# A change to a kernel

A Trainium2 kernel in Tile. Each change is traced through the code before it is run; then its result is given, and at the end why.

## The inputs

From the reference program:

~~~python
D_MODEL = 1024
BATCH = 1
SEQ = 1024
DEPTH = 2
HEAD_DIM = 64
N_MIXERS = 2
A_Q_HEADS = 16
A_KV_HEADS = 4
A_HALF_WINDOW = 128
B_GROUPS = ((128, 1), (512, 4), (2048, 16))
B_Q_HEADS = 8
B_KV_HEADS = 2
D_FF = -(-8 * D_MODEL // (3 * 256)) * 256
A_QKV = (A_Q_HEADS + 2 * A_KV_HEADS) * HEAD_DIM
B_QKV = len(B_GROUPS) * (B_Q_HEADS + 2 * B_KV_HEADS) * HEAD_DIM
A_OUT = A_Q_HEADS * HEAD_DIM
B_OUT = B_Q_HEADS * HEAD_DIM
N_A_LAYERS = (DEPTH + 1) // 2
N_B_LAYERS = DEPTH // 2
RMS_EPS = 1e-6
NEG = -1e30
kernel_name = "hybrid_window_dilated_alibi_encoder"
_drawn_inputs = setup_inputs
def setup_inputs(seed: int = 0) -> dict:
    key = jax.random.key(seed)
    ks = jax.random.split(key, 16)
    D = D_MODEL
    nrm = lambda k, shape, scale: jax.random.normal(k, shape, jnp.float32) * scale
    return {
        "x": nrm(ks[0], (BATCH, SEQ, D), 1.0),
        "c": nrm(ks[1], (BATCH, D), 1.0),
        "ada_w": nrm(ks[2], (DEPTH, D, 6 * D), 0.5 * D ** -0.5),
        "ada_b": nrm(ks[3], (DEPTH, 6 * D), 0.1),
        "norm_mix": 1.0 + nrm(ks[4], (DEPTH, D), 0.05),
        "norm_ffn": 1.0 + nrm(ks[5], (DEPTH, D), 0.05),
        "ffn_w_in": nrm(ks[6], (DEPTH, D, 2 * D_FF), D ** -0.5),
        "ffn_w_out": nrm(ks[7], (DEPTH, D_FF, D), D_FF ** -0.5),
        "a_w_in": nrm(ks[8], (N_A_LAYERS, D, A_QKV), D ** -0.5),
        "a_w_out": nrm(ks[9], (N_A_LAYERS, A_OUT, D), A_OUT ** -0.5),
        "a_sink": nrm(ks[10], (N_A_LAYERS, A_Q_HEADS), 0.5),
        "b_w_in": nrm(ks[11], (N_B_LAYERS, D, B_QKV), D ** -0.5),
        "b_w_out": nrm(ks[12], (N_B_LAYERS, B_OUT, D), B_OUT ** -0.5),
        "final_norm": 1.0 + nrm(ks[13], (D,), 0.05),
    }
def setup_inputs(seed=0):
    import zlib
    import numpy as np
    out = dict(_drawn_inputs(seed))
    spreads = {}
    factors = {'norm_mix': 5.23, 'a_sink': 64.0}
    for name, (base, spread) in spreads.items():
        noise = np.random.default_rng([zlib.crc32(name.encode()), seed]).standard_normal(out[name].shape)
        drawn = base * np.exp(spread * noise) if base else spread * noise
        out[name] = jnp.asarray(drawn.astype(out[name].dtype))
    for name, factor in factors.items():
        out[name] = (out[name] * factor).astype(out[name].dtype)
    return out
~~~

## The kernel

This version passes the check below. Parts that the changes do not touch are left out, as marked.

~~~python
from collections import deque
from contextlib import ExitStack
import concourse.bass as bass
import concourse.tile as tile
from concourse import mybir
F = mybir.dt.float32
R = mybir.dt.float32r
I32 = mybir.dt.int32
AF = mybir.ActivationFunctionType
ALU = mybir.AluOpType
AX = mybir.AxisListType
P = 128
D = 1024
KT = D // P
T = 1024
HT = 512
# ... lines 17 to 19 left out
NEG = -1e30
SLOPE_A = [2.0 ** (-8.0 * k / 16) for k in range(1, 17)]
SLOPE_B = [2.0 ** (-8.0 * k / 24) for k in range(1, 25)]
C_ID, C_SEL, C_W = 0, 128, 160
DIST = {"a": (0, 384), 0: (384, 256), 1: (640, 384), 2: (1024, 128)}
DIST_W = 1152
V_NM, V_NF, V_FN, V_C, V_AB = 0, 16, 32, 40, 48
# ... lines 27 to 43 stand in the diff
FFN_T2, FFN_SQ = 3, 2
LATER = (0, 0, 200, 0)
WAITS = (0, 2, 2, 1)
FIRST_D = tuple((d, 1) for d in range(8))
N_MAX = max(n for _, n in FIRST_D)
def f32(ap):
    return ap.bitcast(F)
def halves(t):
    return slice(t * HT, (t + 1) * HT)
def head_rows(par):
    return slice(64 * par, 64 * par + 64), slice(64 - 64 * par, 128 - 64 * par)
def run(steps):
    for _ in steps:
        pass
class Trunk:
    def __init__(self, ctx, tc, a, out, layers=(0, 1)):
# ... lines 60 to 62 left out
        self.plan, self.ready = deque(), deque()
        self.ada_pe = False
    def sb(self, name):
        return self.tc.tile_pool(name=name, bufs=1, reuse_waits="tile")
    def psum(self, name):
        return self.tc.tile_pool(name=name, bufs=1, space=bass.MemoryType.PSUM, reuse_waits="tile")
    def setup(self):
        nc, ctx, a = self.nc, self.ctx, self.a
        self.const = ctx.enter_context(self.sb("const"))
        self.main = ctx.enter_context(self.sb("main"))
        self.psn = ctx.enter_context(self.psum("psn"))
        self.banks = deque([(self.psn, "d", 2)])
        self.wslots = deque([(self.main, 2)])
        self.norm_bank = self.bank
        self.dram = ctx.enter_context(self.tc.tile_pool(name="dram", bufs=1, space=bass.MemoryType.DRAM))
# ... lines 78 to 89 left out
    def setup_late(self):
# ... lines 91 to 93 left out
        nc.gpsimd.tensor_scalar(self.sink[:, 1], self.sink[:, 0], -1.0, None, op0=ALU.mult)
    def ada_columns(self, layer, acc, tr, pool, cols):
        nc = self.nc
        n = acc.shape[1] // P
        nc.vector.transpose(tr, acc)
        red = pool.tile([P, 4 * n], F, name="ada_r", tag="ada_r", bufs=2)
        nc.vector.tensor_reduce(red, tr.rearrange("p (b j) -> p b j", j=32), axis=AX.X, op=ALU.add)
# ... lines 101 to 105 left out
        bias = self.vec[:, V_AB + 48 * layer:V_AB + 48 * layer + 48]
        nc.vector.tensor_tensor(self.mod[:, layer, cols], ps[:, 0:n], bias[:, cols], op=ALU.add)
    def ada_gain(self, layer, j, k0, k1):
        off = (V_NF if j else V_NM) + 8 * layer
        self.nc.vector.scalar_tensor_tensor(self.gain[:, layer, j, k0:k1], self.mod[:, layer, 24 * j + 8 + k0:24 * j + 8 + k1], 1.0,
                                            self.vec[:, off + k0:off + k1], op0=ALU.add, op1=ALU.mult)
    def ada_steps(self, layer, chunks, pool, bufs=2, abufs=1):
        nc = self.nc
        rest = iter(())
        for c in chunks:
            acc = pool.tile([P, D], F, name="ada_acc", tag="ada_acc", bufs=abufs)
            for k in range(KT):
# ... lines 118 to 120 left out
                if k == 0:
                    nc.vector.tensor_scalar(acc, w, s, None, op0=ALU.mult)
                else:
                    nc.vector.scalar_tensor_tensor(acc, w, s, acc, op0=ALU.mult, op1=ALU.add)
# ... lines 125 to 162 left out
    def weight(self, *key):
        while len(self.ready) < len(self.wslots) and self.plan:
# ... lines 165 to 170 left out
    def square(self, x, k, ssq, pool):
# ... lines 172 to 174 left out
        else:
# ... lines 176 to 178 left out
            self.summed = nc.vector.tensor_tensor(ssq, ssq, sq, op=ALU.add).ins
    def rms(self, ssq, pool, last=False, eng=None):
# ... lines 181 to 186 left out
        nc.scalar.activation(v, ps[:, 0:4], AF.Copy, bias=EPS, scale=1.0 / D)
        e = eng or nc.gpsimd
        e.tensor_scalar(y.bitcast(I32), v.bitcast(I32), -0.5, float(0x5F3759DF), op0=ALU.mult, op1=ALU.add)
        for _ in range(3):
            e.tensor_tensor(t, y, y, op=ALU.mult)
            if eng is nc.vector:
                e.scalar_tensor_tensor(t, t, -0.5, v, op0=ALU.mult, op1=ALU.mult)
                e.scalar_tensor_tensor(y, t, 1.5, y, op0=ALU.add, op1=ALU.mult)
            else:
                e.tensor_tensor(t, t, v, op=ALU.mult)
                e.tensor_scalar(t, t, -0.5, 1.5, op0=ALU.mult, op1=ALU.add)
                e.tensor_tensor(y, y, t, op=ALU.mult)
        dg = pool.tile([P, HT], F, name="dg", tag="t2", bufs=self.t2)
        for j in range(4):
# ... lines 201 to 203 left out
            else:
                nc.vector.tensor_scalar(dj, self.ident, y[:, j:j + 1], None, op0=ALU.mult)
# ... lines 206 to 208 left out
    def htile(self, shape, dtype=R):
        return self.main.tile([P] + shape, dtype, name="h", tag="h", bufs=8)
    def modulate(self, x, k, rb, layer, j, pool, h):
# ... lines 212 to 214 left out
        nc.vector.scalar_tensor_tensor(t, x, self.gain[:, layer, j, k:k + 1], rb, op0=ALU.mult, op1=ALU.mult)
        nc.scalar.activation(h[0], t, AF.Identity, bias=sh)
        nc.vector.scalar_tensor_tensor(h[1], t, sh, f32(h[0]), op0=ALU.add, op1=ALU.subtract)
# ... lines 218 to 223 left out
    def norm_half(self, xs, ssq, layer, j, pool, later=0):
# ... lines 225 to 234 left out
        mm(ps, lhsT=w[1], rhs=x[0], start=False, stop=last)
    def project_steps(self, ps, w, h, n=KT):
        wv = w.rearrange("p s (k f) -> p s k f", f=P)
        for k in range(n):
            if k:
                yield
# ... lines 241 to 248 stand in the diff
            self.fill_step()
    def weave(self, unit, first, second):
        got = None
        gens = deque(g for g in (second, first) if g is not None)
        n = 0
        while gens:
# ... lines 255 to 262 left out
            self.tick(unit + min(n / 9, 1))
        self.tick(unit + 1)
        return got
    def tick(self, at):
        u0, n0 = self.due[0]
        for u, n in self.due[1:]:
            if at <= u:
# ... lines 270 to 276 stand in the diff
        with ExitStack() as es:
            if len(self.marks) > self.look:
                es.enter_context(self.tc.issue_after(self.marks[-1 - self.look]))
            try:
                next(self.fill[0])
            except StopIteration:
                self.fill.popleft()
    def project_rows(self, ps, w, h, c):
        ws = [(v[:, 0, k], v[:, 1, k]) for v in w for k in range(v.shape[2])]
        for k in range(KT):
            self.acc3(ps, (h[k][0][:, c], h[k][1][:, c]), ws[k], k == 0, k == KT - 1)
    def residual(self, x, ps, layer, c, d):
        self.nc.vector.scalar_tensor_tensor(x, ps, self.mod[:, layer, c * 8 + d:c * 8 + d + 1], x, op0=ALU.mult, op1=ALU.add)
    def ffn_begin(self, layer, name, n_act, order):
        self.layer, self.n_act = layer, n_act
        self.fes = ExitStack()
        pools = {n: self.fes.enter_context(self.sb(n + "_" + name)) for n in order.split()}
        self.pool, praw, self.pact, self.pact2, self.paux, px0, self.pwo, px1 = (pools[n] for n in ("t2", "raw", "act", "act2", "aux", "x0", "wo", "x1"))
        self.psf = self.fes.enter_context(self.psum("psf_" + name))
        self.t2, self.sq = FFN_T2, ("sq", FFN_SQ)
        self.raw = deque([(self.main, 1), (praw, 1)])
        self.wslots = deque([(self.main, 2)])
        self.banks = deque([(self.psf, "d", 6)])
        self.norm_bank = lambda: self.psn.tile([P, HT], F, name="ps_d", tag="d", bufs=2)
# ... lines 301 to 304 left out
    def ffn_more(self):
        self.wslots = deque([(self.main, 2)] * 2 + [(self.paux, 1)])
    def bank(self):
        pool, tag, n = self.banks[0]
        self.banks.rotate(-1)
        return pool.tile([P, HT], F, name="ps_d", tag=tag, bufs=n)
    def step(self):
        if self.bg is not None:
            next(self.bg, None)
# ... lines 314 to 318 left out
    def swiglu(self, f, t, gate, up):
# ... lines 320 to 324 left out
        nc.vector.tensor_tensor(u, s, up, op=ALU.mult)
        nc.scalar.activation(act[:, 0, halves(t)], u, AF.Copy)
        nc.vector.tensor_tensor(act[:, 1, halves(t)], u, f32(act[:, 0, halves(t)]), op=ALU.subtract)
    def up_steps(self, layer, f, h, pss, t):
        ws = [self.weight("ffn_w_in", layer, f, gu) for gu in range(2)]
        for gu in range(2):
            pss[gu, t] = self.bank()
        pair = [self.project_steps(pss[gu, t], ws[gu], h) for gu in range(2)]
        for _ in range(KT):
            for p in pair:
                next(p, None)
            yield
    def up_early(self, layer, spill):
        spill["up"] = {}
        yield from self.up_steps(layer, 0, spill["h"], spill["up"], 0)
    def up(self, f, ts=(0, 1)):
        pss = {}
        if len(ts) == 1:
            run(self.up_steps(self.layer, f, self.hf[ts[0]], pss, ts[0]))
        else:
            for gu in range(2):
                w = self.weight("ffn_w_in", self.layer, f, gu)
                for t in ts:
                    pss[gu, t] = ps = self.bank()
                    self.project(ps, w, self.hf[t])
                    self.step()
        for t in ts:
            self.swiglu(f, t, pss[0, t], pss[1, t])
# ... lines 353 to 384 left out
    def probs(self, psp, att, qs, kh, kl, rows, lo, hi, bias, sink, n, l, width, bufs):
        nc = self.nc
        per, np = bufs
        pt = [p[:, g] for p in [att.tile([P, per, width], F, name="p", tag="p", bufs=np) for _ in range(4 // per)] for g in range(per)]
        for g in range(4):
            ps = psp.tile([P, HT], F, name="ps_s", tag="s", bufs=2)
            nc.tensor.matmul(ps[:, lo:hi], lhsT=qs[g], rhs=kh, start=True, stop=False)
            mm = nc.tensor.matmul(ps[:, lo:hi], lhsT=qs[g][rows], rhs=kl, start=False, stop=True)
            self.marks.append(mm.ins)
            nc.vector.tensor_tensor_reduce(pt[g][:, lo:hi], ps[:, lo:hi], bias[g][:, lo:hi], -1.0,
                                           -NEG if sink is None else sink[1][:, g:g + 1],
                                           op0=ALU.add, op1=ALU.min, accum_out=n[:, g:g + 1])
            yield
        if sink is not None:
            st = att.tile([P, 2, 4], F, name="st", tag="st", bufs=6)
            e, r = st[:, 0], st[:, 1]
            nc.vector.tensor_tensor(e, sink[0], n, op=ALU.add)
            nc.scalar.activation(e, e, AF.Exp)
        for g in range(4):
            nc.scalar.activation(pt[g][:, lo:hi], pt[g][:, lo:hi], AF.Exp, bias=n[:, g:g + 1], scale=-1.0, accum_out=l[:, g:g + 1])
        if sink is None:
            return pt
        nc.vector.tensor_tensor(l, l, e, op=ALU.add)
        nc.vector.reciprocal(r, l)
        for g in range(4):
            if g < 3:
                nc.vector.tensor_scalar(pt[g][:, lo:hi], pt[g][:, lo:hi], r[:, g:g + 1], None, op0=ALU.mult)
            else:
                nc.scalar.activation(pt[g][:, lo:hi], pt[g][:, lo:hi], AF.Copy, scale=r[:, g:g + 1])
        return pt
    def weigh(self, psp, att, pt, chunks, out, low, par):
        nc = self.nc
        own, other = head_rows(par)
        po = psp.tile([P, HT], F, name="ps_o", tag="o", bufs=2)
# ... lines 419 to 423 left out
        for i, (col, v, keys) in enumerate(chunks):
            n = slice(0, keys)
            tp = psp.tile([P, HT], F, name="ps_t", tag="t", bufs=2)
# ... lines 427 to 430 left out
            nc.vector.tensor_tensor(pp[n, 1], tp[n], f32(pp[n, 0]), op=ALU.subtract)
# ... lines 432 to 437 left out
        while todo:
            weigh_chunk()
            if todo and len(chunks) < 3:
                yield
        pv = po.rearrange("p (g q) -> p g q", q=P)
        nc.scalar.activation(low, pv[own], AF.Copy)
        nc.vector.tensor_tensor(out, pv[other], low, op=ALU.add)
    def stack_q(self, ps, par, out, view=lambda ap: ap):
        nc = self.nc
# ... lines 447 to 457 stand in the diff
        nc = self.nc
        x = pool.tile([P, HT], F, name="xst", tag="t2", bufs=self.t2)
        nc.sync.dma_start(x, x_src[d, :, halves(t)])
        self.residual(x, ps, layer, 2, d)
        nc.sync.dma_start(x_dst[d], x)
        self.square(x, d, ssq, pool)
# ... lines 464 to 466 left out
    def start(self):
        nc, a = self.nc, self.a
        self.kqv = ExitStack()
        att = self.att = self.kqv.enter_context(self.sb("att_a"))
        self.kh = [att.tile([P, T], R, name=f"kh{i}") for i in range(4)]
        self.kl = [att.tile([P, T], R, name=f"kl{i}") for i in range(2)]
        self.vt = att.tile([P, 8, 4, P], R, name="vt")
        self.q = {}
        self.plan.extend(("a_w_q", 1, g) for g in range(4) if 6 + g >= N_FIRST)
# ... lines 476 to 485 left out
        self.raw2 = self.raw2_es.enter_context(self.sb("raw2"))
        with self.sb("start") as st, self.sb("first") as sf, self.psum("ps_start") as psp:
# ... lines 488 to 495 left out
            self.norm_bank = lambda: psp.tile([P, HT], F, name="ps_n", tag="n")
# ... lines 497 to 502 left out
            rb = self.rms(ssq, st, eng=nc.vector)
            pss = [self.bank() for _ in range(2)] + [psp.tile([P, HT], F, name=f"ps{i}") for i in range(N_FIRST - 2)]
            h = [self.new_h()]
            wss, raws = [], []
            def load_ada(d0, n):
# ... lines 508 to 513 left out
                for d in range(d0, d0 + n):
                    raw = sf.tile([P, N_FIRST * P], F, name="raw1", tag="raw1", bufs=RAW1)
                    raws.append(raw)
                    self.loaded = nc.sync.dma_start(raw, a["a_w_first"][d]).ins
            for c in FIRST_D[:2]:
                load_ada(*c)
            for ci, (d0, n) in enumerate(FIRST_D):
# ... lines 521 to 526 left out
                for k in range(KT):
                    w, s = ws[k], self.cond[:, k:k + 1]
                    if k == 0:
                        nc.vector.tensor_scalar(acc, w, s, None, op0=ALU.mult)
                    elif k < N_DVE:
                        nc.vector.scalar_tensor_tensor(acc, w, s, acc, op0=ALU.mult, op1=ALU.add)
                    else:
                        nc.scalar.activation(acc2 if k == N_DVE else pr, w, AF.Copy, scale=s)
                        if k > N_DVE:
                            nc.gpsimd.tensor_tensor(acc2, acc2, pr, op=ALU.add)
                accs = [acc, acc2] if N_DVE < KT else [acc]
                pa = psp.tile([P, HT], F, name="ps_ada", tag="ada")
# ... lines 539 to 541 left out
                for j in range(2):
                    c = slice(8 * j + d0, 8 * j + d0 + n)
                    nc.vector.tensor_tensor(self.mod[:, 0, c], pa[:, j * n:j * n + n], self.vec[:, V_AB:V_AB + 48][:, c], op=ALU.add)
                self.ada_gain(0, 0, d0, d0 + n)
                for d in range(d0, d0 + n):
                    self.modulate(tiles(0)[d], d, rb, 0, 0, st, h[0][d])
                    wf = self.main.tile([P, 2, D], R, name="w", tag="w", bufs=2)[:, :, 0:N_FIRST * P]
                    self.split_w(wf, raws[d])
# ... lines 550 to 557 stand in the diff
                    self.fetch()
                load_x(1, 1)
# ... lines 560 to 567 stand in the diff
        for par in range(2):
            own, other = head_rows(par)
            hd = self.kh[2 * j + par]
            nc.scalar.activation(hd[own, halves(t)], ps[own], AF.Copy)
            nc.scalar.activation(hd[other, halves(t)], ps[own], AF.Copy)
            self.evac = nc.vector.tensor_tensor(self.kl[j][own, halves(t)], ps[own], f32(hd[own, halves(t)]), op=ALU.subtract).ins
    def q_out_a(self, p, g, t, ps):
        for par in range(2):
            o = self.att.tile([P, HT], R, name="q", tag="q", bufs=16)
            self.stack_q(ps, par, o)
            self.q[(p, g, par, t)] = o
    def layer_a(self, h, x_src):
        nc, a, sb = self.nc, self.a, self.sb
        self.t2, self.sq = 4, ("t2", 4)
        layer = 0
        es = ExitStack()
        psp = es.enter_context(self.psum("psa"))
        self.banks = deque([(self.psn, "d", 2)])
        self.wslots = deque([(self.main, 2)])
        self.norm_bank = self.bank
        kh, kl, vt, q = self.kh, self.kl, self.vt, self.q
        x_mid = self.dram.tile([KT, P, HT], F, name="x_mid_a")
        def k_tile(j, t):
            ps = self.bank()
            self.project(ps, self.weight("a_w_k", j), h[t])
            self.k_out_a(j, t, ps)
        def v_tile(w, tb):
            ps = self.bank()[:, 0:256]
            self.project_rows(ps, w, h[tb // 4], slice((tb % 4) * P, (tb % 4) * P + P))
            pv = ps.rearrange("p (h d) -> p h d", d=64)
            nc.scalar.activation(vt[:, tb, :, 0:64], pv, AF.Copy)
            self.evac = nc.vector.tensor_tensor(vt[:, tb, :, 64:128], pv, f32(vt[:, tb, :, 0:64]), op=ALU.subtract).ins
        def q_tile(p, g, t):
            ps = self.bank()
            yield from self.project_steps(ps, self.weight("a_w_q", p, g), h[t])
# ... lines 603 to 608 stand in the diff
            todo = deque(PRE)
            done = []
            def step():
                done.append(self.evac)
                with ExitStack() as s:
                    if len(done) > PRE_LAG:
                        s.enter_context(self.tc.issue_after(done[-1 - PRE_LAG]))
                    for _ in range(todo.popleft()):
                        next(bg, None)
            for g in range(4):
                if 2 + 4 + g >= N_FIRST:
                    run(q_tile(1, g, 0))
                    step()
            for i in range(2):
                self.load_w(a["a_w_v"][i], w[:, :, 4 * i:4 * i + 4].rearrange("p s k f -> p s (k f)"))
# ... lines 624 to 641 stand in the diff
            lo, hi = (0 if b > 0 else P), (384 if b < 7 else 256)
# ... lines 643 to 650 stand in the diff
            own, other = head_rows(par)
            cs = [c for c in range(3) if 0 <= b - 1 + c <= 7]
            os = wk.tile([P, HT], F, name="os", tag="t2", bufs=self.t2)
            osv = os.rearrange("p (g q) -> p g q", q=P)
            yield from self.weigh(psp, wk, pt, [(c * P, vt[:, b - 1 + c, hd], P) for c in cs], osv[own], osv[other], par)
            osv = osv[own]
            c = slice((b % 4) * P, (b % 4) * P + P)
            nc.scalar.activation(oT[p][0][own, :, c], osv, AF.Copy)
            nc.gpsimd.tensor_tensor(oT[p][1][own, :, c], osv, f32(oT[p][0][own, :, c]), op=ALU.subtract)
        def out_proj(ps, d, oT):
            return self.project_steps(ps, self.weight("a_w_out", d), [(oT[k // 4][0][:, k % 4], oT[k // 4][1][:, k % 4]) for k in range(KT)])
        spill = {}
        def out_0(d):
            ps = self.bank()
            yield from out_proj(ps, d, oTs[0])
            if d == 0:
                spill["ssq"] = self.new_ssq(wk)
                spill["x"] = []
            spill["x"].append(self.out_spill(0, d, ps, layer, x_src, x_mid, spill["ssq"], wk))
# ... lines 670 to 685 stand in the diff
            self.fill_step()
        while pend:
            run(second(*pend.popleft()))
        es.close()
        self.kqv.close()
        self.ffn_begin(layer, "a", 3, ORDER_A)
        self.hf[0] = spill["h"]
        self.swiglu(0, 0, *(spill["up"][gu, 0] for gu in range(2)))
# ... lines 694 to 720 left out
    def layer_b(self, h, x_src):
        nc, a, sb = self.nc, self.a, self.sb
        layer = 1
# ... lines 724 to 729 left out
        es = ExitStack()
        psp = es.enter_context(self.psum("psb"))
        self.banks = deque([(self.psn, "d", 2)])
        self.wslots = deque([(self.main, 2)])
        self.norm_bank = self.bank
        kp = es.enter_context(sb("att_b"))
        self.raw = deque([(self.main, 1), (kp, 1)])
        stats = [kp.tile([P, 2, 8, 2, 4], F, name=f"stat{i}") for i in range(3)]
        dist = {}
        for gi in range(3):
            off, n = DIST[gi]
            dist[gi] = kp.tile([P, n], F, name=f"dist{gi}")
            nc.sync.dma_start(dist[gi], a["dist"][:, off:off + n])
# ... lines 743 to 753 left out
        def k_tile(gi, t):
            if gi not in ks:
                ks[gi] = ([kp.tile([P, T], R, name="kh", tag="kh", bufs=4) for _ in range(2)], kp.tile([P, T], R, name="kl", tag="kl", bufs=2))
            kh, kl = ks[gi]
            ps = self.bank()
            yield from self.project_steps(ps, self.weight("b_w_k", gi), h[t])
            for par in range(2):
                own, other = head_rows(par)
                src = view(gi)(ps[own])
                nc.scalar.activation(part(gi, t, kh[par][own]), src, AF.Copy)
                nc.scalar.activation(part(gi, t, kh[par][other]), src, AF.Copy)
                nc.vector.tensor_tensor(part(gi, t, kl[own]), src, f32(part(gi, t, kh[par][own])), op=ALU.subtract)
        def v_tile(w, tb, pool):
            ps = self.bank()[:, 0:384]
            self.project_rows(ps, w, h[tb // 4], slice((tb % 4) * P, (tb % 4) * P + P))
            pv = ps.rearrange("p (h d) -> p h d", d=64)
            vs = pool.tile([P, 6, P], R, name="vs", tag="vs", bufs=2)
            nc.scalar.activation(vs[:, :, 0:64], pv, AF.Copy)
            nc.vector.tensor_tensor(vs[:, :, 64:128], pv, f32(vs[:, :, 0:64]), op=ALU.subtract)
            nc.sync.dma_start(vd[tb * P:(tb + 1) * P].rearrange("p g h d -> p (g h) d"), f32(vs))
        def q_tile(gi, g, t):
            ps = self.bank()
            yield from self.project_steps(ps, self.weight("b_w_q", gi, g), h[t])
            for par in range(2):
                o = kp.tile([P, HT], R, name="qo", tag="qo", bufs=3)
                n = (1, 4, 16)[gi]
                self.stack_q(ps, par, o if gi == 0 else o.rearrange("p (r i) -> p r i", r=n), view(gi))
                nc.sync.dma_start(qd[gi, g, par, :, halves(t)], f32(o))
# ... lines 782 to 799 left out
        self.banks = deque([(self.psn, "d", 2)])
        self.t2, self.sq = 3, ("t2", 3)
        wk = es.enter_context(sb("work_b"))
# ... lines 803 to 816 left out
        def first(gi, kv, u, q2, bias, v):
            own, _ = head_rows(kv)
            kh, kl = ks[gi]
            lo, hi, k0, bo = 0, 256, 0, 0
            if gi == 0:
                lo, hi = (64 if u == 0 else 0), (192 if u == 7 else 256)
                k0 = u * P - 64
                chunks = [(lo, v[:, u], P - lo), (P, v[:, (u + 1) % 8], hi - P)]
            elif gi == 1:
                lo, hi = (64, 256) if u % 2 else (0, 192)
                k0 = (u // 2) * 256
                bo = 0 if u % 2 else P
                chunks = [(lo, v[:, u // 2 * 2], P), (lo + P, v[:, u // 2 * 2 + 1], 64)]
            else:
                hi, k0 = P, u * P
# ... lines 832 to 839 left out
        def second(gi, kv, u, pt, chunks):
            own, other = head_rows(kv)
# ... lines 842 to 844 left out
            else:
                yield from self.weigh(psp, wk, pt, chunks, os[own], os[other], kv)
                if gi == 1:
                    nc.sync.dma_start(od[1][own, :, u * P:(u + 1) * P], os[own])
                else:
                    nc.sync.dma_start(od[2][own, :, :, u * 64:(u + 1) * 64], os[own].rearrange("p g (t s) -> p g t s", t=2))
        def stat_out(gi, t):
            n = 64 if gi == 2 else 32
            so = wk.tile([64, 2, P], F, name="so", tag="so", bufs=1)
            for s in range(2):
                tp = psp.tile([P, HT], F, name="ps_t", tag="t", bufs=2)
# ... lines 856 to 858 left out
                flat = wk.tile([P, 64], F, name="flat", tag="flat", bufs=2)[:, 0:n]
                nc.vector.tensor_copy(flat.rearrange("p (k g u) -> p k g u", k=2, g=4), stats[gi][:, :, us, s].rearrange("p k u g -> p k g u"))
                nc.tensor.transpose(tq, flat, self.ident)
                if gi == 2:
                    nc.scalar.activation(so[:, s, 0:64].rearrange("p (c r i) -> p r c i", r=2, c=8),
                                         tq[:, 64 * t:64 * t + 64].rearrange("p (r c i) -> p r c i", r=2, c=8), AF.Copy)
                    for hd in range(8):
                        nc.sync.dma_start(dst.rearrange("(h x) (u e) -> h u x e", x=8, u=8)[hd], so[8 * hd:8 * hd + 8, s, 0:64].rearrange("p (x e) -> p x e", x=8))
# ... lines 867 to 873 left out
        def alphas(t):
            ml = wk.tile([64, 2, 3, 64], F, name="ml_all", tag="ml_all", bufs=1)
            for gi in (2, 1, 0):
                nc.sync.dma_start(ml[:, :, gi], sd[t][gi].rearrange("s p j -> p s j"))
            wt = wk.tile([64, 3, 64], F, name="wt", tag="wt", bufs=1)
            top = wk.tile([64, 2, 64], F, name="top", tag="top", bufs=1)
            for s in range(2):
                nc.vector.tensor_copy(wt[:, 1].rearrange("p (i r) -> p i r", r=4), ml[:, s, 1].rearrange("p (r i) -> p i r", r=4))
                nc.vector.tensor_copy(wt[:, 2].rearrange("p (i u r) -> p i u r", u=8, r=2), ml[:, s, 2].rearrange("p (u r i) -> p i u r", u=8, r=2))
                nc.vector.tensor_copy(ml[:, s, 1:3], wt[:, 1:3])
            m, l = ml[:, 0], ml[:, 1]
            nc.vector.tensor_tensor(top[:, 0], m[:, 1], m[:, 2], op=ALU.min)
            nc.vector.tensor_tensor(top[:, 0], top[:, 0], m[:, 0], op=ALU.min)
            for gi in range(3):
                nc.vector.tensor_tensor(wt[:, gi], top[:, 0], m[:, gi], op=ALU.subtract)
            nc.scalar.activation(wt, wt, AF.Exp)
            nc.vector.tensor_tensor(l, wt, l, op=ALU.mult)
            nc.vector.tensor_tensor(top[:, 1], l[:, 0], l[:, 1], op=ALU.add)
            nc.vector.tensor_tensor(top[:, 1], top[:, 1], l[:, 2], op=ALU.add)
            nc.vector.reciprocal(top[:, 1], top[:, 1])
            for gi in range(3):
                nc.vector.tensor_tensor(wt[:, gi], wt[:, gi], top[:, 1], op=ALU.mult)
                nc.sync.dma_start(ad[t][gi].rearrange("h (c j) -> (h c) j", j=64), wt[:, gi])
        def tile2(pool, tag, n):
            return pool.tile([P, 2, HT], F, name="al", tag=tag, bufs=n)
        def out_load(t, i):
# ... lines 900 to 902 left out
            else:
                got = [tile2(wk, *c) for c in (("q2", 2), ("pp", 3))[i:i + 1] * 2]
# ... lines 905 to 911 left out
        def combine_load(t, i):
            got = out_load(t, i)
            rest = (("p", 3),) * 3 if t == 1 and i == 0 else (("pp", 3), ("v", 2), ("v", 2))
            got += [tile2(wk, *c) for c in rest[len(got) - 2:]]
# ... lines 916 to 918 left out
            return got
        def combine(t, i, got):
            if i == 0:
                oTs[t] = [self.htile([4, HT]) for _ in range(2)]
            oT = oTs[t]
            for j in range(2):
# ... lines 925 to 939 stand in the diff
                wcur[0] = self.weight("b_w_out", d // 2)
            return self.project_steps(ps, wcur[0].rearrange("p s (e f) -> p s e f", e=2)[:, :, d % 2], [(oT[0][:, g], oT[1][:, g]) for g in range(4)], 4)
        spill = {}
        def out_0(d):
            ps = self.bank()
            yield from out_proj(ps, d, oTs[0])
            if d == 0:
                spill["ssq"] = self.new_ssq(wk)
                spill["x"] = []
                for i in range(2):
                    x = self.htile([4, HT], F)
                    nc.sync.dma_start(x, x_src[4 * i:4 * i + 4, :, halves(0)].rearrange("k p q -> p k q"))
                    spill["x"] += [x[:, k] for k in range(4)]
            self.residual(spill["x"][d], ps, layer, 2, d)
            self.square(spill["x"][d], d, spill["ssq"], wk)
            if d == KT - 1:
                spill["h"] = self.norm_half(spill["x"], spill["ssq"], layer, 1, wk)
        o1 = [wk.tile([P, 4, HT], F, name=f"o1_{t}") for t in range(2)]
# ... lines 958 to 964 stand in the diff
            units += [(0, kv, u) for kv in range(2) for u in range(4 * t, 4 * t + 4)]
        need = {16: 48, 24: 96, 32: 128, 40: 160}
        pend = deque()
        got = {}
        for i, (gi, kv, u) in enumerate(units):
            self.fill_until(need.get(i, 0))
            if i % 2 == 0:
                q2 = wk.tile([P, 4, 256], R, name="q2", tag="q2", bufs=2)
# ... lines 973 to 981 left out
            if i in (0, 8) or i >= 16 and i % 4 == 0:
                bias = self.bias_tiles(wk, dist[gi], SLOPE_B[8 * gi + 4 * kv:8 * gi + 4 * kv + 4], 5)
                v = v_load(gi, kv, i // 32)
            pend.append((gi, kv, u) + self.weave(i, first(gi, kv, u, q2, bias, v), second(*pend.popleft()) if len(pend) > 1 else None))
# ... lines 986 to 989 left out
                stat_out(1, i // 40)
            elif i == 33:
                stat_out(0, 0)
                alphas(0)
                got[0] = combine_load(0, 0)
            elif i in (35, 37):
# ... lines 996 to 1001 stand in the diff
        alphas(1)
        got = [combine_load(1, 0)]
        while pend:
            run(second(*pend.popleft()))
        got.append(combine_load(1, 1))
        for i in range(2):
            combine(1, i, got[i])
        es.close()
        self.ffn_begin(layer, "b", 4, ORDER_B)
        self.hf[0] = spill["h"]
        self.swiglu(0, 0, *(spill["up"][gu, 0] for gu in range(2)))
        for k in range(KT):
            nc.sync.dma_start(self.xs[0][k], spill["x"][k])
# ... lines 1015 to 1028 left out
    def run(self):
# ... lines 1030 to 1036 left out
        for n, layer in enumerate(self.layers):
# ... lines 1038 to 1041 left out
            def finish(t, ssq):
                if last:
# ... lines 1044 to 1046 left out
                    for t, rb in enumerate(rbs):
                        with self.tc.issue_after(self.summed):
                            for k in range(KT):
                                x = self.xs[t][k]
                                nc.vector.scalar_tensor_tensor(x, x, self.vec[:, V_FN + k:V_FN + k + 1], rb, op0=ALU.mult, op1=ALU.mult)
# ... lines 1052 to 1059 left out
    def start_plain(self):
# ... lines 1061 to 1064 left out
        with self.sb("startp") as st:
# ... lines 1066 to 1074 left out
def _constants(np):
    i = np.arange(P)[:, None]
    j = np.arange(384)[None, :]
    cst = np.zeros((P, C_W), np.float32)
    cst[:, C_ID:C_ID + P] = np.eye(P)
    cst[:, C_SEL:C_SEL + 32] = (np.arange(P)[:, None] % 32 == np.arange(32)[None, :])
    def band(rel, half, dil):
        return np.where(np.abs(rel) <= half, dil * np.abs(rel).astype(np.float32), np.float32(FAR))
    q, k = np.arange(P)[:, None], np.arange(P)[None, :]
    qr, qi = q // 32 % 2, q // 64 * 32 + q % 32
    d3 = np.where(k // 64 == qr, 16.0 * np.abs(k % 64 - qi).astype(np.float32), np.float32(FAR))
    dist = np.concatenate([band(j - 128 - i, 128, 1), band(j[:, :256] - 64 - i, 64, 1), band(j - 128 - i, 64, 4), d3], axis=1)
    return cst, np.ascontiguousarray(dist.astype(np.float32))
def _arrays(np, i):
    c = np.ascontiguousarray
    def cols(w, idx):
        w = w[:, idx]
        return c(w.reshape(KT, P, -1, P).transpose(2, 1, 0, 3)).reshape(-1, P, D)
    def per_part(v):
        return v.reshape(-1, P).T
    o = {}
    o["x"] = c(i["x"][0].T).reshape(KT, P, T)
    o["vec"] = c(np.concatenate([per_part(i["norm_mix"]), per_part(i["norm_ffn"]), per_part(i["final_norm"]),
                                 per_part(i["c"]), per_part(i["ada_b"])], axis=1))
    o["sink"] = c(i["a_sink"])
    o["cst"], o["dist"] = _constants(np)
    o["ada_w"] = c(i["ada_w"])
    w = i["ada_w"][0][:, :2 * D].reshape(KT, P, 2, KT, P)
    for d0, n in FIRST_D:
        o[f"ada_w0_{d0}"] = c(w[:, :, :, d0:d0 + n].transpose(1, 0, 2, 3, 4)).reshape(P, 2 * D * n)
    w = i["ffn_w_in"].reshape(2, KT, P, 2, NF, P)
    o["ffn_w_in"] = c(w.transpose(0, 4, 3, 2, 1, 5)).reshape(2, NF, 2, P, D)
    o["ffn_w_out"] = c(i["ffn_w_out"])
    w = i["a_w_in"][0]
    e = np.arange(64)
# ... lines 1110 to 1116 stand in the diff
    o["b_w_q"] = cols(w, np.concatenate([gi * 512 + kv * 256 + g * 64 + e for gi in range(3) for g in range(4) for kv in range(2)])).reshape(3, 4, P, D)
    o["b_w_k"] = cols(w, 1536 + np.arange(384))
    o["b_w_v"] = c(w[:, 1920:].reshape(4, 2, P, 384).transpose(0, 2, 1, 3)).reshape(4, P, 768)
    rows = np.concatenate([kv * 256 + g * 64 + e for g in range(4) for kv in range(2)])
    w = i["b_w_out"][0][rows].reshape(4, P, 4, 2, P)
    o["b_w_out"] = c(w.transpose(2, 1, 3, 0, 4)).reshape(4, P, D)
# ... lines 1123 to 1125 left out
def kernel(**inputs):
    import numpy as np
    import concourse.bacc as bacc
    from concourse.bass_utils import run_bass_kernel_spmd
    arrays = {f"in_{k}": v for k, v in _arrays(np, {k: np.asarray(inputs[k]) for k in _INS}).items()}
    nc = bacc.Bacc("TRN2", target_bir_lowering=False, num_devices=1)
    aps = {k[3:]: nc.dram_tensor(k, v.shape, F, kind="ExternalInput").ap() for k, v in arrays.items()}
# ... lines 1133 to 1136 left out
    y = np.asarray(r.results[0]["out"]).reshape(D, T)
    return np.ascontiguousarray(y.T)[None]
~~~

## The check

Each version is built for the chip and then run in the instruction-level simulator with its race detector on. The run must end, and the outputs must be finite and agree with the reference within bounds. A version can fail by a data race, a semaphore race, a deadlock, NaN or inf, wrong values, a read of memory that it has not written, or a refusal by the build. The simulator fills memory that was never written with NaN and refuses most reads of bytes that still belong to an earlier tile. Tile gives a tile its slot at its first write; tiles of one tag take their slots in the order in which the code first writes them, while other ready work may be reordered; a deadlock over slots is found when the kernel is built.

## Change 1, to the kernel above

~~~diff
--- before.py
+++ after.py
@@ -27,17 +27,19 @@
 V_W = 144
 N_FIRST = 6
 ADA_LATE = 1
+BIAS_DVE = 5
 PRE_PE = True
 PRE_BUFS = 4, 1
 PRE = (2,) * 14
-PRE_LAG = 9
+PRE_LAG = 4
 N_DVE = 5
 A_BUFS = 2
 RAW1 = 3
-FILL_A = ((0, 4), (0.5, 4), (1, 5), (3, 6), (18, 64), (31, 122), (32, 136))
-FILL_B = ((0, 36), (18, 76), (19, 82), (20, 88), (22, 98), (33, 137), (43, 166), (43.5, 184), (50, 200))
-BANKS_B = "to"
-LOOK_A, LOOK_B = 1, 6
+FILL_A = ((0, 5), (2.5, 5), (3, 6), (18, 64), (31, 122), (32, 140))
+FILL_B = ((0, 38), (17, 76), (19, 81), (20, 98), (22, 100), (33, 143), (38, 158), (41.5, 192), (43, 192), (54, 214))
+BANKS_A, BANKS_B = "", "to"
+COMB = "pvvpvv", "vvvvvv"
+LOOK_A, LOOK_B = 1, 4
 EARLY_A = 3
 ORDER_A = "x0 raw act act2 wo aux t2 x1"
 ORDER_B = "t2 raw act act2 aux x0 wo x1"
@@ -241,8 +243,8 @@
             self.acc3(ps, (wv[:, 0, k], wv[:, 1, k]), h[k], k == 0, k == n - 1)
     def project(self, ps, w, h):
         run(self.project_steps(ps, w, h))
-    def fill_start(self, steps, due, look):
-        self.fill, self.due, self.look, self.made, self.marks = deque(steps), due, look, 0, []
+    def fill_start(self, steps, due, look, most):
+        self.fill, self.due, self.look, self.most, self.made, self.marks = deque(steps), due, look, most, 0, []
         self.fill_until(due[0][1])
     def fill_until(self, n):
         while self.made < n:
@@ -270,7 +272,7 @@
                 n0 += (n - n0) * (at - u0) / (u - u0)
                 break
             u0, n0 = u, n
-        while self.fill and self.made < n0 - 1e-6:
+        while self.fill and self.made < min(n0 - 1e-6, self.most):
             self.fill_step()
     def fill_step(self):
         self.made += 1
@@ -447,11 +449,11 @@
         own, other = head_rows(par)
         nc.scalar.activation(out[own], view(ps[own]), AF.Copy, scale=0.125)
         self.evac = nc.vector.scalar_tensor_tensor(out[other], view(ps[own]), 0.125, f32(out[own]), op0=ALU.mult, op1=ALU.subtract).ins
-    def bias_tiles(self, pool, dist, slopes, bufs):
+    def bias_tiles(self, pool, dist, slopes, bufs, eng=None):
         bs = []
         for s in slopes:
             b = pool.tile([P, 384], F, name="bias", tag="bias", bufs=bufs)
-            self.nc.gpsimd.tensor_scalar(b[:, 0:dist.shape[1]], dist, -s, None, op0=ALU.mult)
+            (eng or self.nc.gpsimd).tensor_scalar(b[:, 0:dist.shape[1]], dist, -s, None, op0=ALU.mult)
             bs.append(b)
         return bs
     def out_spill(self, t, d, ps, layer, x_src, x_dst, ssq, pool):
@@ -550,8 +552,12 @@
                     for i in range(N_FIRST):
                         c = slice(i * P, (i + 1) * P)
                         self.acc3(pss[i], (wf[:, 0, c], wf[:, 1, c]), h[0][d], d == 0, d == KT - 1)
+            for i in range(2):
+                self.q_out_a(0, i, 0, pss[i])
             for j in range(2):
-                self.k_out_a(j, 0, pss[j])
+                self.k_out_a(j, 0, pss[2 + j])
+            for i in range(4, N_FIRST):
+                self.q_out_a((i - 2) // 4, (i - 2) % 4, 0, pss[i])
             self.raw = deque([(self.main, 1), (self.raw2, 1)])
             with self.tc.issue_after(self.loaded):
                 for _ in range(2):
@@ -560,8 +566,6 @@
             for k in range(KT):
                 self.square(tiles(1)[k], k, ssq1, st)
             h.append(self.norm_half(tiles(1), ssq1, 0, 0, st))
-            for i in range(2, N_FIRST):
-                self.q_out_a((i - 2) // 4, (i - 2) % 4, 0, pss[i])
         return h
     def k_out_a(self, j, t, ps):
         nc = self.nc
@@ -603,6 +607,7 @@
             self.q_out_a(p, g, t, ps)
         with self.raw2_es, sb("pre_w") as prew, sb("pre") as pre:
             self.norm_bank = lambda: psp.tile([P, HT], F, name="ps_n", tag="o", bufs=2)
+            self.banks += [(psp, tag, 2) for tag in BANKS_A]
             bg = self.ada_steps(0, (2, 3, 4), pre, *PRE_BUFS)
             self.ada_pe = PRE_PE
             w = prew.tile([P, 3, KT, 256], R, name="wv")[:, 0:2]
@@ -624,18 +629,19 @@
             for tb in range(4):
                 v_tile([w], tb)
                 step()
+            for tb in range(4, 8):
+                v_tile([w], tb)
+                step()
             for j in range(2):
                 k_tile(j, 1)
                 step()
-            for tb in range(4, 8):
-                v_tile([w], tb)
-                step()
             run(bg)
         self.ada_pe = False
+        self.banks = deque([(self.psn, "d", 2)])
         self.norm_bank = self.bank
-        wk = es.enter_context(sb("work_a"))
+        wp, wk = (es.enter_context(sb(n)) for n in ("probs_a", "work_a"))
         self.raw = deque([(self.main, 1)])
-        dist = wk.tile([P, 384], F, name="dist")
+        dist = wp.tile([P, 384], F, name="dist")
         nc.sync.dma_start(dist, a["dist"][:, 0:384])
         def first(hd, b, bias):
             p, par, t = hd // 2, hd % 2, b // 4
@@ -643,8 +649,8 @@
             k0 = (b - 1) * P
             own, _ = head_rows(par)
             c = slice((b % 4) * P, (b % 4) * P + P)
-            ml = wk.tile([P, 2, 4], F, name="ml", tag="ml", bufs=6)
-            return self.probs(psp, wk, [q[(p, g, par, t)][:, c] for g in range(4)], kh[hd][:, k0 + lo:k0 + hi], kl[p][own, k0 + lo:k0 + hi],
+            ml = wp.tile([P, 2, 4], F, name="ml", tag="ml", bufs=6)
+            return self.probs(psp, wp, [q[(p, g, par, t)][:, c] for g in range(4)], kh[hd][:, k0 + lo:k0 + hi], kl[p][own, k0 + lo:k0 + hi],
                               own, lo, hi, bias, [self.sink[:, s, 4 * hd:4 * hd + 4] for s in range(2)], ml[:, 0], ml[:, 1], 384, (1, 11))
         def second(hd, b, pt, oT):
             p, par = hd // 2, hd % 2
@@ -670,16 +676,18 @@
             if d == KT - 1:
                 spill["h"] = self.norm_half(spill["x"], spill["ssq"], layer, 1, wk)
         oTs = []
-        self.fill_start([q_tile(p, g, 1) for p in range(2) for g in range(4)] + [out_0(d) for d in range(KT)] + [self.up_early(layer, spill)], FILL_A, LOOK_A)
+        self.fill_start([q_tile(p, g, 1) for p in range(2) for g in range(4)] + [out_0(d) for d in range(KT)] + [self.up_early(layer, spill)], FILL_A, LOOK_A, 64)
         units = [(t, hd, b) for t in range(2) for hd in range(4) for b in range(4 * t, 4 * t + 4)]
         pend = deque()
         for i, (t, hd, b) in enumerate(units):
             if i % 16 == 0:
                 oTs.append([[self.htile([4, HT]) for _ in range(2)] for _ in range(2)])
+            if i == 18:
+                self.most = 1000
             if i in (16, 24):
                 self.fill_until(32 * (i // 8 - 1))
             if b % 4 == 0:
-                bias = self.bias_tiles(wk, dist, SLOPE_A[4 * hd:4 * hd + 4], 6)
+                bias = self.bias_tiles(wp, dist, SLOPE_A[4 * hd:4 * hd + 4], 6, nc.vector if i < BIAS_DVE else None)
             pt = self.weave(i, first(hd, b, bias), second(*pend.popleft()) if len(pend) > 1 else None)
             pend.append((hd, b, pt, oTs[t]))
         while self.fill:
@@ -925,15 +933,16 @@
                 g = 2 * i + j
                 o2, o3, *al = (x[:, j] for x in got)
                 s, w2, w3 = (wk.tile([P, HT], F, name=n, tag="t2", bufs=self.t2) for n in ("s", "w2", "w3"))
-                nc.vector.tensor_tensor(w3.rearrange("p (i j r) -> p j r i", j=8, r=2), o3.rearrange("p (j r i) -> p j r i", r=2, i=32),
+                e = [nc.vector if x == "v" else nc.gpsimd for x in COMB[t]]
+                e[0].tensor_tensor(w3.rearrange("p (i j r) -> p j r i", j=8, r=2), o3.rearrange("p (j r i) -> p j r i", r=2, i=32),
                                         al[2].rearrange("p (i j r) -> p j r i", j=8, r=2), op=ALU.mult)
-                nc.vector.tensor_tensor(w2.rearrange("p (i r) -> p r i", r=4), o2.rearrange("p (r i) -> p r i", r=4),
+                e[1].tensor_tensor(w2.rearrange("p (i r) -> p r i", r=4), o2.rearrange("p (r i) -> p r i", r=4),
                                         al[1].rearrange("p (i r) -> p r i", r=4), op=ALU.mult)
-                nc.vector.tensor_tensor(s, o1[t][:, g], al[0], op=ALU.mult)
-                nc.gpsimd.tensor_tensor(w2, w2, w3, op=ALU.add)
-                nc.vector.tensor_tensor(s, s, w2, op=ALU.add)
+                e[2].tensor_tensor(s, o1[t][:, g], al[0], op=ALU.mult)
+                e[3].tensor_tensor(w2, w2, w3, op=ALU.add)
+                e[4].tensor_tensor(s, s, w2, op=ALU.add)
                 nc.scalar.activation(oT[0][:, g], s, AF.Copy)
-                nc.vector.tensor_tensor(oT[1][:, g], s, f32(oT[0][:, g]), op=ALU.subtract)
+                e[5].tensor_tensor(oT[1][:, g], s, f32(oT[0][:, g]), op=ALU.subtract)
         wcur = {}
         def out_proj(ps, d, oT):
             if d % 2 == 0:
@@ -958,7 +967,7 @@
         oTs = [None, None]
         steps = [k_tile(1, t) for t in range(2)] + [q_tile(gi, g, 0) for gi in (1, 0) for g in range(4)]
         steps += [k_tile(0, t) for t in range(2)] + [q_tile(gi, g, 1) for gi in (1, 0) for g in range(4)]
-        self.fill_start(steps + [out_0(d) for d in range(KT)] + [self.up_early(layer, spill)], FILL_B, LOOK_B)
+        self.fill_start(steps + [out_0(d) for d in range(KT)] + [self.up_early(layer, spill)], FILL_B, LOOK_B, 160)
         units = [(2, kv, u) for kv in range(2) for u in range(8)]
         for t in range(2):
             units += [(1, kv, 2 * r + t) for kv in range(2) for r in range(4)]
@@ -996,6 +1005,8 @@
                 combine(0, (i - 35) // 2, got[0])
                 if i == 35:
                     got[0] = combine_load(0, 1)
+                else:
+                    self.most = 1000
         while self.fill:
             self.fill_step()
         stat_out(0, 1)
@@ -1110,7 +1121,7 @@
     pair = [np.concatenate([((2 * p + par) * 4 + g) * 64 + e for par in range(2)]) for p in range(2) for g in range(4)]
     o["a_w_q"] = cols(w, np.concatenate(pair)).reshape(2, 4, P, D)
     o["a_w_k"] = cols(w, 1024 + np.arange(256))
-    o["a_w_first"] = c(w[:, np.concatenate([1024 + np.arange(256)] + pair[:N_FIRST - 2])]).reshape(KT, P, N_FIRST * P)
+    o["a_w_first"] = c(w[:, np.concatenate(pair[:2] + [1024 + np.arange(256)] + pair[2:N_FIRST - 2])]).reshape(KT, P, N_FIRST * P)
     o["a_w_v"] = c(w[:, 1280:].reshape(2, 4, P, 256).transpose(0, 2, 1, 3)).reshape(2, P, D)
     o["a_w_out"] = cols(i["a_w_out"][0][np.concatenate(pair)], np.arange(D))
     w = i["b_w_in"][0]
~~~

### Trace

1. The diff, in order.
 - Constants: `BIAS_DVE`, `PRE_LAG` 9 to 4, new `FILL_A`/`FILL_B`, `BANKS_A = ""`, `COMB`, `LOOK_B` 6 to 4.
 - `fill_start`/`tick`: a cap `self.most`.
 - `bias_tiles`: an engine argument, tag "bias".
 - `start`: q and k leave different `pss` banks, q earlier; tag "q".
 - `layer_a` preamble: `self.banks += [...]`, v tiles 4 to 7 before `k_tile(j, 1)`, banks reset.
 - `wk` split into `probs_a` and `work_a`; tags "ml", "p", "st", "bias" and `dist` move.
 - `layer_a` loop: cap 64, lifted at `i == 18`.
 - `combine`: engines chosen by `COMB[t]`.
 - `layer_b`: cap 160, lifted after the combine at i = 37.
 - `_arrays`: column order of `a_w_first`.

2. Columns against banks. The host now packs `pair[:2] + [1024 + np.arange(256)] + pair[2:N_FIRST - 2]`: with N_FIRST = 6 these are pair 0, pair 1, 256 k columns, pair 2, pair 3, six blocks of 128. `pss[i]` takes columns `i*P`. So pss[0], pss[1] hold q (0,0) and (0,1); pss[2], pss[3] hold k 0 and 1; pss[4], pss[5] hold pairs 2 and 3. The code calls `q_out_a(0, i, 0, pss[i])`, `k_out_a(j, 0, pss[2 + j])`, and `(i - 2) // 4, (i - 2) % 4` = (0,2), (0,3) for i = 4, 5. Every block matches.

3. Does moving those evacuations break the "q" tag? Its first-write order is still g = 0, 1, 2, 3, two tiles each: 8 tiles. The preamble adds `q_tile(1, g, 0)` for g = 0..3 (2+4+g >= 6 always), 8 more. That is 16, equal to `bufs=16`. `self.att` and `self.q` exist before the calls. `self.evac` is set by each out routine before any `step()`. The psum tiles belong to `psp` and `psn`, both open. Sound.

4. Preamble count. `todo = deque(PRE)` has 14 entries; `step()` runs 4 times for q, 4 and 4 for v, 2 for k: 14. `done[-1 - PRE_LAG]` with lag 4 needs five entries, and `len(done) > PRE_LAG` guards it. The edge always points to an earlier traced vector instruction, so it cannot by itself close a cycle. v tiles use `load_w` and `w`, not `self.weight`, so the planned order q then k is unchanged; `vt`, `kh` have separate columns. `self.banks +=` of an empty list comprehension on a deque adds nothing.

5. Pool split. `probs` gets `wp` as `att` and creates "p" and "st" there; `weigh` still gets `wk`. "ml", `dist` and "bias" are all created through `wp`. No tag is written in one pool and expected in the other. Total bytes are the same tiles in two pools. `es.close()` closes in reverse order. `dist` is DMA-loaded before `bias_tiles` reads it.

6. Bias on VectorE. `i < 5` and `b % 4 == 0` give i = 0 and i = 4: eight tiles on 6 slots. Tiles 7 and 8 reuse tiles 1 and 2, read by `tensor_tensor_reduce` of units 0..3, all earlier in the code and on the same VectorE. Could a vector write wait on a later vector read? No, units 0..3 finish their `first` inside `weave` before i = 4. The operand form (SBUF fp32, immediate) is legal on VectorE, which the Trainium skill lists for scalar operations. From i = 8 on GpSimd takes over.

7. Fill in layer A. Steps: q tiles 8 x 8 = 64 (seven yields and a stop), out_0 8 x 8 = 64, up_early 8 + 1 = 9; total 137. First: `due[0]` makes 5, inside q (0,0,·,1). Between 0 and 2.5 the interpolation adds (5-5)*... = 0. Step 8 comes at 3 + 2/3.87 = 3.5, as before, since (3,6) to (18,64) is unchanged.
 That step writes q (0,0,1,1), whose slot must come from one of the sixteen t = 0 tiles; the first to come free are (0,g,0,0), last read in unit 3, partly later in the code. Does it stall for ever? The units use `psp` banks and "p" tiles, none written by the fill; fill PE work carries the edges, the units carry none. The units progress and release the slot.
 Middle: at u = 18, n0 = 64. out_0 is step 65 and needs oTs[0], whose last writer is the `second` of unit 15, run at i = 17. The cap 64 is lifted at i = 18, after it. Last: (32,140) exceeds 137, but `while self.fill` stops it; `fill_until` is called only with 32 and 64.

8. The "h" tag in A: oTs[1] first writes at i = 18 take h[1] slots, whose readers are steps up to 64, traced by the end of i = 17. spill["h"] comes at step 128, about u = 31.3, after oTs[1][1] is first written at i = 26. Its four slots are those of oTs[0], read by out_0 up to step 128. The order holds.

9. Fill in layer B. Steps: k 16, q 64 (80), k 16 (96), q 64 (160), out_0 8 x 4 = 32 (192), up_early 9 (201). `need` wants 48, 96, 128, 160 at 16, 24, 32, 40. out_0 starts at 161 and reads oTs[0], written by combines at i = 35 and 37. At u = 38 the schedule gives 158, and the cap of 160 goes only after the second combine. (38,158) to (41.5,192) follows. End: at 48, n0 = 202 >= 201.
 The early k_tile(0, 0) writes kh on slots of gi = 2. Step 88 falls near u = 19.4, past units 0..15. Closed. x in out_0 uses the rest of h[0]; norm_half at 192 uses h[1], last read at 160.

10. Combine engines. For t = 0, GpSimd does `e[0]` (w3) and `e[3]` (w2 + w3); all operands are SBUF tiles, so the rule in the Trainium skill's PSUM page against GpSimd is not touched. The two GpSimd instructions stay on the same partitions, so the Q7 core hazard of the GPSIMD page does not arise; w2 comes from VectorE and Tile emits that wait. First-write order of "t2" stays w3, w2, s. For t = 1 all six are VectorE, same data. `al` has three entries because `got` has five. The formulas are unchanged.

11. `LOOK_B` 4: `marks[-5]` is guarded by `len(self.marks) > self.look` and is an earlier matmul. `fill_start` has two printed callers, both with the fourth argument. `weight` and the fetch body are left out; the diff does not reorder planned keys.

12. Weighing. No fault was found. The riskiest access is out_0's read of oTs[0] under the faster schedules; `self.most` with the lifts at 18 and after the combine at i = 37 closes it. The residual risk is a slot cycle in the reworked fill pace, which the traced orders do not show. The forecast is that it passes.

Verdict before the run: it passes the check (chance of passing: 86 in 100).

### Result

The version passed the check.

## Why change 1 passed

A near version read memory that it had not written, or went out of bounds:

~~~text
RuntimeError: Attempt to read data for sbuf tensor h_12371 (id: 1374) accessed memory that's potentially conflicting with
  - h_9030 (line 212, 
~~~

From that version to this one (the hunks that bear on the fault; 2 others are left out):

~~~diff
--- before.py
+++ after.py
@@ -37,5 +37,5 @@
 RAW1 = 3
 FILL_A = ((0, 5), (2.5, 5), (3, 6), (18, 64), (31, 122), (32, 140))
-FILL_B = ((0, 34), (17, 76), (19, 83), (20, 94), (20.5, 96), (22, 98), (33, 137), (40.5, 192), (43, 192), (48, 204), (54, 204))
+FILL_B = ((0, 38), (17, 76), (19, 81), (20, 98), (22, 100), (33, 143), (38, 158), (41.5, 192), (43, 192), (54, 214))
 BANKS_A, BANKS_B = "", "to"
 COMB = "pvvpvv", "vvvvvv"
@@ -244,6 +244,6 @@
     def project(self, ps, w, h):
         run(self.project_steps(ps, w, h))
-    def fill_start(self, steps, due, look):
-        self.fill, self.due, self.look, self.made, self.marks = deque(steps), due, look, 0, []
+    def fill_start(self, steps, due, look, most):
+        self.fill, self.due, self.look, self.most, self.made, self.marks = deque(steps), due, look, most, 0, []
         self.fill_until(due[0][1])
     def fill_until(self, n):
@@ -273,5 +273,5 @@
                 break
             u0, n0 = u, n
-        while self.fill and self.made < n0 - 1e-6:
+        while self.fill and self.made < min(n0 - 1e-6, self.most):
             self.fill_step()
     def fill_step(self):
@@ -966,5 +968,5 @@
         steps = [k_tile(1, t) for t in range(2)] + [q_tile(gi, g, 0) for gi in (1, 0) for g in range(4)]
         steps += [k_tile(0, t) for t in range(2)] + [q_tile(gi, g, 1) for gi in (1, 0) for g in range(4)]
-        self.fill_start(steps + [out_0(d) for d in range(KT)] + [self.up_early(layer, spill)], FILL_B, LOOK_B)
+        self.fill_start(steps + [out_0(d) for d in range(KT)] + [self.up_early(layer, spill)], FILL_B, LOOK_B, 160)
         units = [(2, kv, u) for kv in range(2) for u in range(8)]
         for t in range(2):
@@ -1004,4 +1006,6 @@
                 if i == 35:
                     got[0] = combine_load(0, 1)
+                else:
+                    self.most = 1000
         while self.fill:
             self.fill_step()
~~~

The riskiest place is the background step `out_0(0)`, which reads `oT[0][:, g]` for g = 0 to 3. `combine(0, 0)` at i = 35 writes only g = 0 and 1; `combine(0, 1)`, after the weave of i = 37, writes g = 2 and 3. The 160 projection steps come first, so steps 163 and 164 read g = 2 and 3.

In the near version, `(33, 137)` to `(40.5, 192)` rises 55/7.5 = 7.33 per unit. Step 161 falls due after u = 36.14 and step 163 after 36.41, during unit 36. The code therefore read columns that no earlier line had written, in a slot holding an older "h" tile. The message fits: `h_12371` against `h_9030`, both "h" tiles. It does not name the instruction, so the pair is likely g = 2, not shown.

Here `(38, 158)` permits only 158 steps by the end of unit 37, and step 161 falls due after u = 38.2. `min(n0 - 1e-6, self.most)`, with 160 until the second combine, is a second guard; the schedule never reaches it. The rule, from the code and the check: a dependency exists only on a write traced before the read. The earlier passing kernel, 29 steps over 10 units from `(33, 137)`, reached step 161 after u = 40.9.

On a chip. No chip run of this version is shown, and a pass in the simulator leaves that open.

The trace in hindsight. The forecast was right. Step 9 decided it: out_0 starts at 161, the combine ends at i = 37, and the schedule gives 158 at 38.

Step 7, "Step 8 comes at 3 + 2/3.87 = 3.5": it is due once n0 passes 7, at 3 + 1/3.87 = 3.26. Step 7, "`fill_until` is called only with 32 and 64": `fill_start` also calls it, with 5. Step 12 says `self.most` "closes it": in layer B the cap of 160 is never reached before it is lifted, since `(38, 158)` already holds; `self.most` is a spare guard.

Steps 8 and 9 partly guess at "h" and "kh" slots: `htile` and the "kh" tiles in `k_tile` are printed, but `new_h` and the calls that make the gi = 2 tiles are left out; the pass settles those doubts as to a deadlock over slots, which is found when the kernel is built.

To carry over. When the pace of interleaved background steps changes, compute the unit at which the first step reading a tile is emitted, and check that every column it reads is written earlier in the code, not only the tile's first part.
